# A change to a kernel

A Trainium2 kernel in Tile. Each change is traced through the code before it is run; then its result is given, and at the end why.

## The inputs

From the reference program:

~~~python
D_MODEL = 1024
BATCH = 1
SEQ = 256
DEPTH = 1
D_MIX = D_MODEL
D_CONV = D_MIX // 2
CONV_GROUPS = 8
CONV_GROUP_DIM = D_CONV // CONV_GROUPS
CONV_WIDTH = 3
GDN_HEADS = 4
GDN_HEAD_DIM = (D_MIX - D_CONV) // GDN_HEADS
GDN_WIDTH = GDN_HEADS * GDN_HEAD_DIM
GDN_CONV_WIDTH = 4
GDN_CHUNK = 64
D_FF = 2816
NORM_EPS = 1e-6
D_IN_PROJ = 3 * D_CONV + 4 * GDN_WIDTH + 2 * GDN_HEADS
CONV_DIM = 1024
CONV_KERNEL = 31
N_HEADS = 8
QK_NOPE_DIM = 128
QK_ROPE_DIM = 64
V_HEAD_DIM = 128
Q_LORA_RANK = 384
KV_LORA_RANK = 256
ROPE_THETA = 10000.0
Q_BLOCK = 128
D_FF_2 = 4 * D_MODEL
N_BRANCHES = 2
EPS = 1e-6
IN_WIDTHS = (2 * CONV_DIM, Q_LORA_RANK, KV_LORA_RANK, QK_ROPE_DIM, N_BRANCHES * D_MODEL)
IN_DIM = sum(IN_WIDTHS)
IN_SPLIT = tuple(int(v) for v in np.cumsum(IN_WIDTHS)[:-1])
_drawn_inputs = setup_inputs
def setup_inputs(seed=0):
    out = dict(first_inputs(seed))
    for name, value in second_inputs(seed + 1).items():
        if name != "x":
            out[name + "_2"] = value
    return out
def setup_inputs(seed=0):
    import zlib
    import numpy as np
    out = dict(_drawn_inputs(seed))
    spreads = {}
    factors = {'gdn_A_log': 3.783,
     'gdn_dt_bias': 8.0,
     'gdn_out_norm': 3.848,
     'ffn2_norm': 3.378,
     'b_ada_2': 3.886,
     'g_pre_mix_2': 7.503,
     'g_post_mix_2': 8.0,
     'g_pre_mlp_2': 8.0,
     'g_post_mlp_2': 8.0,
     'conv_b_2': 52.902,
     'conv_norm_g_2': 7.974,
     'conv_norm_b_2': 64.0,
     'q_norm_g_2': 8.0,
     'kv_norm_g_2': 8.0}
    for name, (base, spread) in spreads.items():
        noise = np.random.default_rng([zlib.crc32(name.encode()), seed]).standard_normal(out[name].shape)
        drawn = base * np.exp(spread * noise) if base else spread * noise
        out[name] = __import__('jax').numpy.asarray(drawn.astype(out[name].dtype))
    for name, factor in factors.items():
        out[name] = (out[name] * factor).astype(out[name].dtype)
    return out
~~~

## The kernel

This version passes the check below. Parts that the changes do not touch are left out, as marked.

~~~python
from contextlib import ExitStack
import numpy as np
import concourse.bass as bass
import concourse.tile as tile
from concourse import mybir
from concourse._compat import with_exitstack
F32 = mybir.dt.float32
F32R = mybir.dt.float32r
I32 = mybir.dt.int32
AF = mybir.ActivationFunctionType
ALU = mybir.AluOpType
AX = mybir.AxisListType
D = 1024
EPS = 1e-6
# ... lines 15 to 20 left out
COFF = {}
# ... lines 22 to 36 left out
def make_const():
# ... lines 38 to 44 left out
    v = {
        "ident": r == s, "ind2": r // 64 == np.arange(2)[None, :], "ones": np.ones((128, 1)),
        "maskb": np.concatenate([np.zeros((128, 128)), np.where(r >= s, 0.0, -1e30)], 1),
        "eps": np.full((128, 1), EPS), "invf": np.tile(np.append(invf, 0.0), (128, 1)),
# ... lines 49 to 61 left out
def layout(inputs):
# ... lines 63 to 83 left out
    lat = w[:, 2048:2752].reshape(8, 128, 704).transpose(1, 0, 2)
# ... lines 85 to 101 left out
def block_kernel(ctx: ExitStack, tc: tile.TileContext, W: dict, out: bass.AP, dbg=None):
    nc = tc.nc
    V, S, P, G = nc.vector, nc.scalar, nc.tensor, nc.gpsimd
# ... lines 105 to 110 left out
    natp = pool("nat", 2)
# ... lines 112 to 121 left out
    def C(n):
        o, w = KOFF[n]
        return con[:, o:o + w]
    def col(n, i=0, w=1):
        o, _ = COFF[n]
        return cols[:, o + i:o + i + w]
    ident = C("ident")
    TS = [slice(0, 128), slice(128, 256)]
    HS = [slice(0, 512), slice(512, 1024)]
    def ps():
        return psp.tile([128, 512], F32, name="ps")
    def ph(t=128):
        return ps().rearrange("p (h t) -> p h t", t=t)
    def small(n):
        return sm.tile([128, 8], F32, name="sm")[:, :n]
    lo_eng = [V]
# ... lines 138 to 141 left out
    def weights(name, u):
# ... lines 143 to 146 left out
        S.copy(hi[:, :n], raw[:, :n])
        lo_eng.append(lo_eng.pop(0))
        lo_eng[-1].tensor_tensor(out=lo[:, :n], in0=raw[:, :n], in1=hi[:, :n].bitcast(F32), op=ALU.subtract)
        return hi, lo
    def mm3(o, whi, wlo, x, first=True, last=True, nat=False):
        xh, xl = x
        for i, (a, b) in enumerate(((whi, xh), (whi, xl), (wlo, xh))):
            l, r = (b, a) if nat else (a, b)
# ... lines 155 to 160 stand in the diff
        for b in range(nb // 256):
            p = ph(256)
            for n in range(2):
# ... lines 164 to 196 stand in the diff
    def acc4():
        return [[ps() for _ in range(2)] for _ in range(2)]
    def bcast_row(name):
        n = W[name].shape[1]
        r = rowp.tile([128, D], F32, name="row")
        nc.sync.dma_start(r[:, :n], W[name].to_broadcast([128, n]))
        return r
    def xt_tiles():
        return [xtp.tile([128, 8, 256], F32R, name="x" + n) for n in "hl"]
    def xt_list(x, n=8, k0=0):
        return [(x[0][:, k0 + k, :], x[1][:, k0 + k, :]) for k in range(n)]
    def transpose_split(xn, x, t, n=4, k0=0):
        p = ph()
        for k in range(n):
            P.transpose(p[:, k, :], xn[:, k * 128:(k + 1) * 128], ident)
        split(x[0][:, k0:k0 + n, TS[t]], x[1][:, k0:k0 + n, TS[t]], p[:, :n, :])
    def rstd_of(ss, n, mul):
        r = small(n)
        S.activation(r, ss, AF.Sqrt, scale=mul, bias=C("eps"))
        V.reciprocal(out=r, in_=r)
        return r
    def want_sqrt():
        S.activation(small(1), C("eps"), AF.Sqrt)
    def sumsq(src, junk):
        ss = small(1)
        S.activation(junk, src, AF.Square, accum_out=ss)
        return ss
    def norm_to(x, t, src, r, row, shift=None):
        xn = natp.tile([128, D], F32, name="nat")
        for n in range(2):
            s = HS[n]
# ... lines 228 to 234 stand in the diff
                                   op0=ALU.mult, op1=ALU.add)
    def rms(t):
        j = natp.tile([128, D], F32, name="nat")
        return rstd_of(sumsq(xs[t], j), 1, 1.0 / D)
    xs = []
    for t in range(2):
        a = cst.tile([128, D], F32, name=f"x{t}")
        nc.sync.dma_start(a, W["x"][t])
        xs.append(a)
    nc.scalar.dma_start(con, W["const"])
    row0 = bcast_row("ffn1_norm")
# ... lines 246 to 248 left out
    def ada_gen(pl, u0, u1):
# ... lines 250 to 252 left out
        for u in range(u0, u1):
            raw = load("ada", u, 2048)
            for i in range(2):
                j = pl.tile([128, D], F32, name="adaj")
                V.tensor_tensor_reduce(out=j, in0=raw[:, i * D:i * D + D], in1=crow, op0=ALU.mult, op1=ALU.add,
                                       scale=1.0, scalar=0.0, accum_out=mod[:, 2 * u + i:2 * u + i + 1])
# ... lines 259 to 261 left out
        V.tensor_tensor(out=mod, in0=mod, in1=col("b_ada_2", 0, 48), op=ALU.add)
# ... lines 263 to 266 left out
        for i, (g, o) in enumerate((("g_post_mix_2", 16), ("g_post_mlp_2", 40))):
            V.tensor_tensor(out=modc[:, 16 + i * 8:24 + i * 8], in0=mod[:, o:o + 8], in1=col(g, 0, 8), op=ALU.mult)
        for i, o in enumerate((0, 24)):
            V.tensor_copy(modc[:, 32 + i * 8:40 + i * 8], mod[:, o:o + 8])
        p = ps()
        P.transpose(p[:48, :128], modc, ident)
# ... lines 273 to 275 left out
        yield
    def mod_row(i):
# ... lines 278 to 296 stand in the diff
                    in_pair(j, t)
                    gh, gl = tiles()
                    split(gh, gl, t)
# ... lines 300 to 314 stand in the diff
                p = ps()
# ... lines 316 to 356 stand in the diff
    def hcol(a):
        return a.unsqueeze(2).to_broadcast([128, 4, 128])
    def mm4(lhs, rhs, tr=False, n=128):
        p = ph(n)
        for h in range(4):
            if tr:
                P.transpose(p[:, h, :], lhs(h), ident)
# ... lines 364 to 370 stand in the diff
        def mh(t=128):
            return m2.tile([128, 512], F32, name="m2").rearrange("p (h t) -> p h t", t=t)
# ... lines 373 to 383 left out
        zs = [mh() for _ in range(2)]
        ba = nar("ba", 8)
        def use_z(t, i, p):
            S.activation(zs[t][:, i * 2:i * 2 + 2, :], p[:, :256].rearrange("p (h d) -> p h d", d=128), AF.Silu)
# ... lines 388 to 394 stand in the diff
        Dn, DT = [mh(), mh()], [mh(), mh()]
        def decays():
            S.activation(beta, ba[:, :, 0:4], AF.Exp, scale=-1.0)
            V.tensor_scalar(out=beta, in0=beta, scalar1=1.0, scalar2=None, op0=ALU.add)
            V.reciprocal(out=beta, in_=beta)
            V.tensor_tensor(out=sp, in0=ba[:, :, 4:8], in1=sml[:, 4:8].unsqueeze(1).to_broadcast([128, 2, 4]), op=ALU.add)
            V.tensor_scalar(out=t0, in0=sp, scalar1=-1.0, scalar2=None, op0=ALU.mult)
            V.tensor_tensor(out=t0, in0=t0, in1=sp, op=ALU.max)
            S.activation(t0, t0, AF.Exp, scale=-1.0)
            V.tensor_scalar(out=t1, in0=t0, scalar1=1.0, scalar2=None, op0=ALU.add)
# ... lines 405 to 421 left out
            for c in range(2):
                p = mm4(lambda h: gc[:, c, h:h + 1].to_broadcast([128, 128]), lambda h: ident)
                for h in range(4):
                    g1 = gc[:, c, h:h + 1]
# ... lines 426 to 444 left out
        def padded():
            pd = padp.tile([128, 260], F32, name="pad")
            G.memset(pd[:, 0:3], 0.0)
            return pd
        qkv = {n: mxp.tile([128, 4, 256], F32, name="T" + n) for n in "kqv"}
        qT, kT, vT = qkv["q"], qkv["k"], qkv["v"]
        def qkv_fill(n):
            u0, w0 = {"k": (8, 4), "q": (6, 0), "v": (10, 8)}[n]
            for u in range(2):
                def use(b, p):
                    for i in range(2):
                        pd = padded()
                        S.copy(pd[:, 3:259], p[:, i, :])
# ... lines 458 to 484 stand in the diff
            yield
            for c in range(2):
                p = mm4(lambda h: kT[:, h, cs[c]], lambda h: kT[:, h, cs[c]])
                V.tensor_tensor(out=Dn[c], in0=p, in1=Dn[c], op=ALU.mult)
            yield
            for c in range(2):
                L = Dn[c]
                p = mm4(lambda h: L[:, h, :], None, True)
                x = mh()
                S.copy(x, p)
                Xm.append(x)
# ... lines 496 to 506 left out
            for l in range(1, 7):
                b = 1 << l
                ms = []
                for c in range(2):
# ... lines 511 to 515 left out
                    ms.append(m1)
                yield
                for c in range(2):
# ... lines 519 to 521 left out
                    for a, d, e in ((Tm[c], p, 0), (Ym[c], q, 1)):
                        V.tensor_tensor(out=half4(a, l, e), in0=half4(a, l, e), in1=d.rearrange("p h (n b) -> p h n b", b=b),
                                        op=ALU.subtract)
# ... lines 525 to 531 stand in the diff
                V.tensor_tensor(out=b, in0=p, in1=hcol(beta[:, c, :]), op=ALU.mult)
                bv.append(b)
            yield
            for c in range(2):
                p = mm4(lambda h: kT[:, h, cs[c]], lambda h: qT[:, h, cs[c]])
                V.tensor_tensor(out=DT[c], in0=p, in1=DT[c], op=ALU.mult)
            p = mm4(lambda h: kT[:, h, cs[0]], None, True)
            kd = mh()
# ... lines 540 to 565 left out
            def norm(c):
                o = os_[c]
                sq = mh()
# ... lines 569 to 591 left out
        rc = nar("rc", 8)
        def conv_fill():
            for u in range(2):
                cc = mh(256)
                pds = []
                def use_cc(b, p):
                    S.copy(cc, p)
                def use_ch(b, p):
                    for i in range(2):
                        pd = padded()
                        V.tensor_tensor(out=pd[:, 3:259], in0=p[:, i, :], in1=cc[:, i, :], op=ALU.mult)
                        taps(pd, 3, "conv_short_w", u * 2 + i, yc[:, u * 2 + i, :])
                def use_cb(b, p):
                    y = yc[:, u * 2:u * 2 + 2, :]
# ... lines 606 to 621 stand in the diff
                G.tensor_copy(rx[:, c, :].rearrange("p (g e) -> p g e", e=64),
                              rc[:, c, u * 4:u * 4 + 4].unsqueeze(2).to_broadcast([128, 4, 64]))
            p = ph(256)
            for i in range(2):
                for c in range(2):
                    P.matmul(out=p[:, i, cs[c]], lhsT=rx[:, c, i * 128:i * 128 + 128], rhs=ident, start=True, stop=True)
            for i in range(2):
                k = u * 2 + i
# ... lines 630 to 665 stand in the diff
        X, fn, gs, sh = X3
        residual(t, acc, 0.5)
        j = natp.tile([128, D], F32, name="nat")
        s1 = sumsq(xs[t], j)
        V.tensor_tensor(out=xs[t], in0=xs[t], in1=fn, op=ALU.mult)
        s2 = sumsq(xs[t], j)
        r1 = rstd_of(s1, 1, 1.0 / D)
        f = small(1)
        V.tensor_tensor(out=f, in0=r1, in1=r1, op=ALU.mult)
# ... lines 675 to 685 stand in the diff
        def mh(t=256):
            return m2.tile([128, 512], F32, name="n2").rearrange("p (h t) -> p h t", t=t)
# ... lines 688 to 691 left out
        ang, rn = [mh()[:, 0, 0:64].rearrange("p (t d) -> p t d", d=32) for _ in range(2)]
        def rotary():
            V.tensor_copy(pos, posi)
            for t in range(2):
                V.tensor_scalar(out=ang[:, t, :], in0=C("invf")[:, 0:32], scalar1=pos[:, t:t + 1], scalar2=None, op0=ALU.mult)
# ... lines 697 to 707 left out
            V.tensor_scalar(out=rn, in0=rn, scalar1=-1.0, scalar2=float(np.pi / 2), op0=ALU.mult, op1=ALU.add)
            S.activation(cos, rn, AF.Sin)
        def rope(o, src, t, h):
            def tb(a):
                return a[:, t, :].unsqueeze(1).unsqueeze(1).to_broadcast([128, h, 2, 32])
            a = m2.tile([128, 512], F32, name="n2")[:, :h * 64].rearrange("p (h e d) -> p h e d", e=2, d=32)
# ... lines 714 to 721 stand in the diff
        Lt = xt_tiles()
        LL = xt_list(Lt, 5)
        krT = mxp.tile([128, 2, 256], F32, name="krT")
        rotary()
        lw = [(weights("lat", 0), 3), (weights("lat", 1), 3), (weights("lat2", 0), 2)]
        lat = []
        for t in range(2):
            a, b = ps(), ps()
            lat.append((a, b))
            k = 0
            for (hi, lo), kk in lw:
                for i in range(kk):
                    for p, o, w in ((a, 0, 384), (b, 384, 320)):
# ... lines 735 to 751 stand in the diff
            S.copy(krT[:, :, t * 128:t * 128 + 128], p[:, 0:256].rearrange("p (e t) -> p e t", t=128))
        uc = mxp.tile([128, 8, 256], F32, name="uc")
        pads = {}
        def glu_fill(j):
            sg = mh()
            def use_b(b, p):
                S.activation(sg, p, AF.Sigmoid)
            def use_a(b, p):
                for i in range(2):
                    pd = padp.tile([128, 286], F32, name="pad2")
# ... lines 762 to 769 stand in the diff
                    yield
                acc = ps()[:, :256]
                for k in range(31):
                    src = pads[c][:, k:k + 256]
                    w = col("conv_w_2", c * 31 + k)
                    if k == 0:
                        V.tensor_scalar(out=acc, in0=src, scalar1=w, scalar2=col("conv_b_2", c), op0=ALU.mult, op1=ALU.add)
                    else:
                        V.scalar_tensor_tensor(out=uc[:, c, :] if k == 30 else acc, in0=src, scalar=w, in1=acc,
                                               op0=ALU.mult, op1=ALU.add)
                    if k % n == n - 1:
                        yield
            yield
        O = []
        scale = 1.0 / float(np.sqrt(192.0))
        qT, kT = [mxp.tile([128, 4, 256], F32, name=n) for n in ("qT", "kT")]
        vn = mxp.tile([128, 2, 512], F32, name="vn")
# ... lines 787 to 792 stand in the diff
                    s = slice(k * 256, k * 256 + 256)
# ... lines 794 to 805 stand in the diff
                for n in range(2):
                    for k in range(2):
# ... lines 808 to 831 stand in the diff
                                               op1=ALU.max, scale=1.0, scalar=-3e38, accum_out=mx[:, e:e + 1])
                    V.tensor_scalar(out=mx, in0=mx, scalar1=-scale, scalar2=None, op0=ALU.mult)
                    for e in range(2):
                        S.activation(s[:, e, :], s[:, e, :], AF.Exp, bias=mx[:, e:e + 1], scale=scale, accum_out=sm_[:, e:e + 1])
# ... lines 836 to 849 stand in the diff
                    h = hp * 2 + e
                    hs = slice(h * 128, h * 128 + 128)
                    P.matmul(out=p[:, e, 0:128], lhsT=vn[:, 0, hs], rhs=pa[:, e, 0:128], start=True, stop=True)
                    P.matmul(out=p[:, e, 128:256], lhsT=vn[:, 0, hs], rhs=pa[:, e, 128:256], start=True, stop=False)
                    P.matmul(out=p[:, e, 128:256], lhsT=vn[:, 1, hs], rhs=pb[:, e, :], start=False, stop=True)
                k = g * 4 + hp * 2
                split(O[0][:, k:k + 2, :], O[1][:, k:k + 2, :], p)
                yield
        ga, gb = [mxp.tile([128, 8, 256], F32, name=n) for n in ("ga", "gb")]
# ... lines 859 to 866 stand in the diff
            for c in range(8):
                s = uc[:, c, :]
                if sq:
                    s = mh()[:, 0, :]
                    S.activation(s, uc[:, c, :], AF.Square)
                P.matmul(out=st, lhsT=ones_r, rhs=s, start=c == 0, stop=c == 7)
            return st
        Yx = []
        def ln_work():
# ... lines 876 to 884 left out
            S.activation(rs, p, AF.Sqrt, scale=1.0 / D, bias=C("eps"))
            V.reciprocal(out=rs, in_=rs)
            yield
            Yx.extend(xt_tiles())
            for c in range(0, 8, 2):
                u2 = uc[:, c:c + 2, :]
                V.tensor_tensor(out=u2, in0=u2, in1=rs.unsqueeze(1).to_broadcast([128, 2, 256]), op=ALU.mult)
                for i in (c, c + 1):
# ... lines 893 to 920 stand in the diff
            s = slice(u * 2, u * 2 + 2)
            def use_y(b, p):
# ... lines 923 to 933 stand in the diff
        V.tensor_tensor(out=s0, in0=s0, in1=s1, op=ALU.add)
        r = rstd_of(s0, 1, 1.0 / D)
        y = natp.tile([128, D], F32, name="nat")
        for n in range(2):
            s = HS[n]
            V.scalar_tensor_tensor(out=y[:, s], in0=acc[n], scalar=r, in1=gp[:, s], op0=ALU.mult, op1=ALU.mult)
            V.tensor_tensor(out=xs[t][:, s], in0=y[:, s], in1=xs[t][:, s], op=ALU.add)
# ... lines 941 to 967 stand in the diff
        def use(t, i, p):
# ... lines 969 to 977 stand in the diff
           for n, a in arrays.items()}
# ... lines 979 to 981 left out
def kernel(**inputs):
    import concourse.bacc as bacc
    from concourse.bass_utils import run_bass_kernel_spmd
# ... lines 985 to 989 left out
~~~

## The check

Each version is built for the chip and then run in the instruction-level simulator with its race detector on. The run must end, and the outputs must be finite and agree with the reference within bounds. A version can fail by a data race, a semaphore race, a deadlock, NaN or inf, wrong values, a read of memory that it has not written, or a refusal by the build. The simulator fills memory that was never written with NaN and refuses most reads of bytes that still belong to an earlier tile. Tile gives a tile its slot at its first write; tiles of one tag take their slots in the order in which the code first writes them, while other ready work may be reordered; a deadlock over slots is found when the kernel is built.

## Change 1, to the kernel above

~~~diff
--- before.py
+++ after.py
@@ -155,6 +155,22 @@
             P.matmul(out=o, lhsT=l, rhs=r, start=first and i == 0, stop=last and i == 2)
     def tok(x, t):
         return x[0][:, TS[t]], x[1][:, TS[t]]
+    deferred, workers = [], []
+    def later(n, fn):
+        deferred.append([n, fn])
+    def flush():
+        while deferred:
+            deferred.pop(0)[1]()
+    def tick():
+        for d in deferred:
+            d[0] -= 1
+        while deferred and deferred[0][0] <= 0:
+            deferred.pop(0)[1]()
+        for g in workers:
+            next(g, None)
+    def drain(g):
+        for _ in g:
+            pass
     def t_unit(name, u, X, nb=256, consume=None):
         hi, lo = weights(name, u)
         nk = len(X)
@@ -164,33 +180,34 @@
                 for k in range(nk):
                     s = slice(k * nb + b * 256 + n * 128, k * nb + b * 256 + n * 128 + 128)
                     mm3(p[:, n, :], hi[:, s], lo[:, s], X[k], k == 0, k == nk - 1)
-                if n == 0:
-                    yield
-            consume(b, p)
-            yield
+                    if k == 3 and nk == 8:
+                        tick()
+                if n == 1:
+                    consume(b, p)
+                tick()
     def n_half(acc, w, X, t, first, last):
         for n in range(2):
             for k in range(len(X)):
                 s = slice(k * 1024 + n * 512, k * 1024 + n * 512 + 512)
                 mm3(acc[n], w[0][:, s], w[1][:, s], tok(X[k], t), first and k == 0, last and k == len(X) - 1, nat=True)
+            tick()
     def n_acc(acc, name, u, X, first, last):
         w = weights(name, u)
         for t in range(2):
             n_half(acc[t], w, X, t, first, last)
-            yield
-    def n_tail(acc, items, finish, first=False):
+    def n_tail(acc, items, fin, first=False):
         ws = [weights(name, u) for name, u, _ in items]
-        for t in range(2):
-            for i, (_, _, X) in enumerate(items):
-                n_half(acc[t], ws[i], X, t, first and i == 0, i == len(items) - 1)
-            finish(t)
-    def drain(g):
-        for _ in g:
-            pass
-    def weave(fill, work, n=1):
-        for _ in fill:
-            for _ in range(n):
-                next(work, None)
+        for i, (_, _, X) in enumerate(items):
+            n_half(acc[0], ws[i], X, 0, first and i == 0, i == len(items) - 1)
+        g = fin(0, acc[0])
+        next(g)
+        for i, (_, _, X) in enumerate(items):
+            if i == len(items) - 1:
+                drain(g)
+            n_half(acc[1], ws[i], X, 1, first and i == 0, i == len(items) - 1)
+        g = fin(1, acc[1])
+        next(g)
+        return g
     def split(hi, lo, src):
         S.copy(hi, src)
         V.tensor_tensor(out=lo, in0=src, in1=hi.bitcast(F32), op=ALU.subtract)
@@ -228,7 +245,9 @@
             V.scalar_tensor_tensor(out=xn[:, s], in0=src[:, s], scalar=r, in1=row[:, s], op0=ALU.mult, op1=ALU.mult)
             if shift is not None:
                 V.tensor_tensor(out=xn[:, s], in0=xn[:, s], in1=shift[:, s], op=ALU.add)
-            transpose_split(xn[:, s], x, t, 4, n * 4)
+        yield
+        for n in range(2):
+            transpose_split(xn[:, HS[n]], x, t, 4, n * 4)
     def residual(t, acc, scale):
         for n in range(2):
             V.scalar_tensor_tensor(out=xs[t][:, HS[n]], in0=acc[n], scalar=scale, in1=xs[t][:, HS[n]],
@@ -278,19 +297,18 @@
         r = rowp.tile([128, D], F32, name="row")
         nc.sync.dma_start(r, modr[i:i + 1, :].to_broadcast([128, D]))
         return r
-    def ffn_like(n_out, pairs, in_pair, lead, finish, ada=None, hold=3, nlead=1):
+    def ffn_like(n_out, pairs, in_pair, lead, fin, ada=None, hold=3, nlead=1):
         with ExitStack() as es:
             fa = es.enter_context(tc.tile_pool(name="fa", bufs=3))
             fg = es.enter_context(tc.tile_pool(name="fg", bufs=8))
-            acc = None
-            todo = []
             def tiles():
                 return [fg.tile([128, 2, 256], F32R, name="fg") for _ in range(2)]
+            gs = [tiles() for _ in range(nlead)]
+            lead(gs, fa)
+            acc = acc4()
+            todo = []
             for j in range(pairs):
                 if j < nlead:
-                    if j == 0:
-                        gs = [tiles() for _ in range(nlead)]
-                        lead(gs, fa)
                     gh, gl = gs[j]
                 else:
                     t = fa.tile([128, 2, 256], F32, name="fa")
@@ -300,15 +318,15 @@
                 if ada is not None:
                     for _ in range(2 if j % 3 == 1 else 1):
                         next(ada, None)
-                if acc is None:
-                    acc = acc4()
                 todo.append((n_out, j, [(gh[:, n, :], gl[:, n, :]) for n in range(2)]))
-                if j >= nlead and len(todo) > (hold if j == pairs - 1 else 1):
-                    while len(todo) > (hold if j == pairs - 1 else 1):
-                        nm, u, X2 = todo.pop(0)
-                        drain(n_acc(acc, nm, u, X2, u == 0, False))
-            n_tail(acc, todo, lambda t: finish(t, acc[t]))
-    def lead_units(names, XL, n, consume):
+                while j >= nlead and len(todo) > 1 and todo[0][1] < pairs - hold:
+                    flush()
+                    nm, u, X2 = todo.pop(0)
+                    n_acc(acc, nm, u, X2, u == 0, False)
+            if ada is not None:
+                drain(ada)
+            return n_tail(acc, todo, fin)
+    def lead_units(names, XL, n, consume, g1):
         ws = [weights(*u) for u in names]
         for t in range(2):
             for i, (hi, lo) in enumerate(ws):
@@ -316,41 +334,48 @@
                 for k in range(8):
                     s = slice(k * n, k * n + n)
                     mm3(p[:, :n], hi[:, s], lo[:, s], tok(XL[k], t), k == 0, k == 7, nat=True)
+                    if k == 3:
+                        tick()
                 consume(t, i, p)
-    def ffn(name, XL, finish, u0, u1):
+                tick()
+            if t == 0:
+                drain(g1)
+    def ffn(name, XL, fin, g1, u0, u1):
         with ExitStack() as es:
             ada = ada_gen(es.enter_context(tc.tile_pool(name="ada", bufs=1)), u0, u1)
-            ffn_body(name, XL, finish, ada)
-    def ffn_body(name, XL, finish, ada):
-        def in_pair(j, t):
-            drain(t_unit(name + "_in", j, XL, consume=lambda b, p: S.activation(t, p, AF.Silu)))
-            drain(t_unit(name + "_in", 11 + j, XL,
-                         consume=lambda b, p: V.tensor_tensor(out=t, in0=p, in1=t, op=ALU.mult)))
-            if j == 10:
-                want_sqrt()
-        def lead(gs, fa):
-            tmp = {}
-            def use(t, i, p):
-                if i % 2 == 0:
-                    a = tmp[t] = fa.tile([128, 2, 256], F32, name="fa").rearrange("p a b -> p (a b)")
-                    S.activation(a[:, :256], p[:, :256], AF.Silu)
-                else:
-                    a = tmp[t]
-                    V.tensor_tensor(out=a[:, :256], in0=p[:, :256], in1=a[:, :256], op=ALU.mult)
-                    transpose_split(a, gs[i // 2], t, 2)
-            lead_units([(name + "_in", i // 2 + 11 * (i % 2)) for i in range(2 * len(gs))], XL, 256, use)
-        ffn_like(name + "_out", 11, in_pair, lead, finish, ada)
+            def in_pair(j, t):
+                t_unit(name + "_in", j, XL, consume=lambda b, p: S.activation(t, p, AF.Silu))
+                t_unit(name + "_in", 11 + j, XL,
+                       consume=lambda b, p: V.tensor_tensor(out=t, in0=p, in1=t, op=ALU.mult))
+                if j == 10:
+                    want_sqrt()
+            def lead(gs, fa):
+                tmp = {}
+                def use(t, i, p):
+                    if i % 2 == 0:
+                        a = tmp[t] = fa.tile([128, 2, 256], F32, name="fa").rearrange("p a b -> p (a b)")
+                        S.activation(a[:, :256], p[:, :256], AF.Silu)
+                    else:
+                        a = tmp[t]
+                        V.tensor_tensor(out=a[:, :256], in0=p[:, :256], in1=a[:, :256], op=ALU.mult)
+                        later(2, lambda: transpose_split(a, gs[i // 2], t, 2))
+                lead_units([(name + "_in", i // 2 + 11 * (i % 2)) for i in range(2 * len(gs))], XL, 256, use, g1)
+            return ffn_like(name + "_out", 11, in_pair, lead, fin, ada)
+    def to_ffn(scale, norm):
+        st = []
+        def fin(t, acc):
+            if t == 0:
+                st.extend([xt_tiles(), bcast_row(norm)])
+            residual(t, acc, scale)
+            yield from norm_to(st[0], t, xs[t], rms(t), st[1])
+        return st, fin
     X = xt_tiles()
     want_sqrt()
-    for t in range(2):
-        norm_to(X, t, xs[t], rms(t), row0)
-    X1 = []
-    def finish1(t, acc):
-        if t == 0:
-            X1.extend([xt_tiles(), bcast_row("mix_norm")])
-        residual(t, acc, 0.5)
-        norm_to(X1[0], t, xs[t], rms(t), X1[1])
-    ffn("ffn1", xt_list(X), finish1, 0, 12)
+    drain(norm_to(X, 0, xs[0], rms(0), row0))
+    g1 = norm_to(X, 1, xs[1], rms(1), row0)
+    next(g1)
+    X1, fin = to_ffn(0.5, "mix_norm")
+    g1 = ffn("ffn1", xt_list(X), fin, g1, 0, 12)
     dump("h1", xs[0])
     def bh(ap):
         return ap.unsqueeze(1).to_broadcast([128, 4, 128])
@@ -364,7 +389,7 @@
             else:
                 P.matmul(out=p[:, h, :], lhsT=lhs(h), rhs=rhs(h), start=True, stop=True)
         return p
-    def mixer1(es, XL, finish):
+    def mixer1(es, XL, fin, g1):
         mxp = es.enter_context(tc.tile_pool(name="mx", bufs=1))
         m2 = es.enter_context(tc.tile_pool(name="m2", bufs=10))
         padp = es.enter_context(tc.tile_pool(name="pad", bufs=2))
@@ -388,7 +413,7 @@
             V.tensor_copy(ba[:, t, i * 4:i * 4 + 4], p[:, 256:260])
             if i:
                 G.tensor_tensor(out=zs[t], in0=zs[t], in1=bh(rowg), op=ALU.mult)
-        lead_units([("mix_z", 0), ("mix_z", 1)], XL, 260, use_z)
+        lead_units([("mix_z", 0), ("mix_z", 1)], XL, 260, use_z, g1)
         beta, sp, t0, t1, t2, u1 = [nar(n) for n in ("beta", "sp", "t0", "t1", "t2", "u1")]
         gc, egc, nbe = nar("gc"), nar("egc"), nar("nbe")
         kdec = mxp.tile([128, 4], F32, name="kdec")
@@ -458,27 +483,30 @@
                         dst = qkv[n][:, u * 2 + i, :]
                         taps(pd, 4, "gdn_conv_w", w0 + u * 2 + i, dst)
                         S.activation(dst, dst, AF.Silu)
-                yield from t_unit("mix_t", u0 + u, XL, consume=use)
+                t_unit("mix_t", u0 + u, XL, consume=use)
         cs = TS
         rk, rq = nar("rk"), nar("rq")
         def l2(T, r):
+            sqs = [mh(256), mh(256)]
+            for i in range(2):
+                S.activation(sqs[i], T[:, i * 2:i * 2 + 2, :], AF.Square)
+            yield
             stat = ps()
-            for h in range(0, 4, 2):
-                sq = mh(256)
-                S.activation(sq, T[:, h:h + 2, :], AF.Square)
-                for e in range(2):
-                    for c in range(2):
-                        o = c * 4 + h + e
-                        P.matmul(out=stat[:, o:o + 1], lhsT=sq[:, e, cs[c]], rhs=C("ones"), start=True, stop=True)
+            for h in range(4):
+                for c in range(2):
+                    P.matmul(out=stat[:, c * 4 + h:c * 4 + h + 1], lhsT=sqs[h // 2][:, h % 2, cs[c]], rhs=C("ones"),
+                             start=True, stop=True)
             rv = r.rearrange("p c h -> p (c h)")
             S.activation(rv, stat[:, :8], AF.Sqrt, bias=C("eps"))
             V.reciprocal(out=rv, in_=rv)
+            yield
         Tm = [mxp.tile([128, 4, 128], F32, name=f"T{c}") for c in range(2)]
         Ym = [mxp.tile([128, 4, 128], F32, name=f"Y{c}") for c in range(2)]
         Xm, bv = [], []
         def inverse():
-            l2(kT, rk)
-            yield
+            while "k" not in have:
+                yield
+            yield from l2(kT, rk)
             for c in range(2):
                 p = mm4(lambda h: rk[:, c, h:h + 1].to_broadcast([128, 128]), lambda h: ident)
                 V.tensor_tensor(out=kT[:, :, cs[c]], in0=p, in1=kT[:, :, cs[c]], op=ALU.mult)
@@ -525,7 +553,9 @@
                 yield
         def gdn(Y):
             vn = [vT[:, :, cs[c]] for c in range(2)]
-            l2(qT, rq)
+            while "v" not in have:
+                yield
+            yield from l2(qT, rq)
             for c in range(2):
                 p = mm4(lambda h: vT[:, h, cs[c]], None, True)
                 b = mh()
@@ -606,16 +636,20 @@
                     V.tensor_tensor(out=y, in0=p, in1=y, op=ALU.mult)
                     sq = mh(256)
                     S.activation(sq, y, AF.Square)
-                    st = ps().rearrange("p (c g) -> p c g", g=4)[:, 0:2, :]
-                    for i in range(2):
-                        for c in range(2):
-                            P.matmul(out=st[:, c, i * 2:i * 2 + 2], lhsT=sq[:, i, cs[c]], rhs=C("ind2"), start=True, stop=True)
-                    r = rc[:, :, u * 4:u * 4 + 4]
-                    S.activation(r, st, AF.Sqrt, scale=1.0 / 64, bias=C("eps"))
-                    V.reciprocal(out=r, in_=r)
-                yield from t_unit("mix_t", 2 + u, XL, consume=use_cc)
-                yield from t_unit("mix_t", 4 + u, XL, consume=use_ch)
-                yield from t_unit("mix_t", u, XL, consume=use_cb)
+                    def stats():
+                        st = ps().rearrange("p (c g) -> p c g", g=4)[:, 0:2, :]
+                        for i in range(2):
+                            for c in range(2):
+                                P.matmul(out=st[:, c, i * 2:i * 2 + 2], lhsT=sq[:, i, cs[c]], rhs=C("ind2"),
+                                         start=True, stop=True)
+                        r = rc[:, :, u * 4:u * 4 + 4]
+                        S.activation(r, st, AF.Sqrt, scale=1.0 / 64, bias=C("eps"))
+                        V.reciprocal(out=r, in_=r)
+                    later(2, stats)
+                    later(4, lambda: conv_out(Y, u))
+                t_unit("mix_t", 2 + u, XL, consume=use_cc)
+                t_unit("mix_t", 4 + u, XL, consume=use_ch)
+                t_unit("mix_t", u, XL, consume=use_cb)
         def conv_out(Y, u):
             rx = mh(256)
             for c in range(2):
@@ -630,36 +664,36 @@
                 V.scalar_tensor_tensor(out=yc[:, k, :], in0=p[:, i, :], scalar=col("conv_out_norm", k), in1=yc[:, k, :],
                                        op0=ALU.mult, op1=ALU.mult)
             split(Y[0][:, u * 2:u * 2 + 2, :], Y[1][:, u * 2:u * 2 + 2, :], yc[:, u * 2:u * 2 + 2, :])
-        weave(qkv_fill("k"), decays())
-        inv = inverse()
-        weave(qkv_fill("q"), inv)
-        weave(qkv_fill("v"), inv)
+        have = set()
+        Yt = []
+        def run_all():
+            yield from decays()
+            yield from inverse()
+            yield from gdn(Yt)
+        work = run_all()
+        workers.append(work)
+        for n in "kqv":
+            qkv_fill(n)
+            have.add(n)
         Y = xt_tiles()
+        Yt.extend(Y)
         YL = xt_list(Y)
-        work = (x for g in (inv, gdn(Y)) for x in g)
-        weave(conv_fill(), work)
-        for u in range(2):
-            conv_out(Y, u)
+        conv_fill()
+        flush()
         acc = acc4()
-        weave(n_acc(acc, "mix_out", 0, YL[0:2], True, False), work, 2)
-        weave(n_acc(acc, "mix_out", 1, YL[2:4], False, False), work, 2)
+        n_acc(acc, "mix_out", 0, YL[0:2], True, False)
         drain(work)
+        workers.remove(work)
         want_sqrt()
-        n_tail(acc, [("mix_out", 2, YL[4:6]), ("mix_out", 3, YL[6:8])], lambda t: finish(t, acc[t]))
-    def to_ffn(scale, norm):
-        st = []
-        def finish(t, acc):
-            if t == 0:
-                st.extend([xt_tiles(), bcast_row(norm)])
-            residual(t, acc, scale)
-            norm_to(st[0], t, xs[t], rms(t), st[1])
-        return st, finish
+        return n_tail(acc, [("mix_out", u, YL[u * 2:u * 2 + 2]) for u in range(1, 4)], fin)
     with ExitStack() as es:
         X2, fin = to_ffn(1.0, "ffn2_norm")
-        mixer1(es, xt_list(X1[0]), fin)
+        lo_eng[:] = [G]
+        g1 = mixer1(es, xt_list(X1[0]), fin, g1)
+        lo_eng[:] = [V]
     dump("h2", xs[1])
     X3 = []
-    def finish3(t, acc):
+    def fin3(t, acc):
         if t == 0:
             X3.append(xt_tiles())
             X3.extend([bcast_row("final_norm"), mod_row(0), mod_row(4)])
@@ -675,11 +709,11 @@
         V.tensor_tensor(out=f, in0=f, in1=s2, op=ALU.mult)
         r2 = rstd_of(f, 1, 1.0 / D)
         V.tensor_tensor(out=r2, in0=r2, in1=r1, op=ALU.mult)
-        norm_to(X, t, xs[t], r2, gs, sh)
+        yield from norm_to(X, t, xs[t], r2, gs, sh)
         V.tensor_scalar(out=xs[t], in0=xs[t], scalar1=r1, scalar2=None, op0=ALU.mult)
-    ffn("ffn2", xt_list(X2[0]), finish3, 12, 24)
+    g1 = ffn("ffn2", xt_list(X2[0]), fin3, g1, 12, 24)
     dump("h3", xs[0])
-    def mixer2(es, XL, finish):
+    def mixer2(es, XL, fin, g1):
         mxp = es.enter_context(tc.tile_pool(name="my", bufs=1))
         m2 = es.enter_context(tc.tile_pool(name="n2", bufs=4))
         padp = es.enter_context(tc.tile_pool(name="pad2", bufs=3))
@@ -714,8 +748,8 @@
             b = m2.tile([128, 512], F32, name="n2")[:, :h * 64].rearrange("p (h e d) -> p h e d", e=2, d=32)
             V.tensor_tensor(out=a, in0=src, in1=tb(cos), op=ALU.mult)
             V.tensor_tensor(out=b, in0=src, in1=tb(sin), op=ALU.mult)
-            G.tensor_tensor(out=o[:, :, 0, :], in0=a[:, :, 0, :], in1=b[:, :, 1, :], op=ALU.subtract)
-            G.tensor_tensor(out=o[:, :, 1, :], in0=a[:, :, 1, :], in1=b[:, :, 0, :], op=ALU.add)
+            V.tensor_tensor(out=o[:, :, 0, :], in0=a[:, :, 0, :], in1=b[:, :, 1, :], op=ALU.subtract)
+            V.tensor_tensor(out=o[:, :, 1, :], in0=a[:, :, 1, :], in1=b[:, :, 0, :], op=ALU.add)
         rows = rowp.tile([128, D], F32, name="row")
         nc.sync.dma_start(rows[:, 0:384], W["q_norm_g_2"].to_broadcast([128, 384]))
         nc.sync.dma_start(rows[:, 384:640], W["kv_norm_g_2"].to_broadcast([128, 256]))
@@ -735,17 +769,25 @@
                         s = slice(i * 704 + o, i * 704 + o + w)
                         mm3(p[:, :w], hi[:, s], lo[:, s], tok(XL[k], t), k == 0, k == 7, nat=True)
                     k += 1
+                    tick()
+            if t == 0:
+                drain(g1)
         def lat_norm(t):
-            for p, o, n, k0 in ((lat[t][0], 0, 384, 0), (lat[t][1], 384, 256, 3)):
+            xns = []
+            for p, o, n in ((lat[t][0], 0, 384), (lat[t][1], 384, 256)):
                 xn = natp.tile([128, D], F32, name="nat")
                 r = rstd_of(sumsq(p[:, :n], xn[:, :n]), 1, 1.0 / n)
                 V.scalar_tensor_tensor(out=xn[:, :n], in0=p[:, :n], scalar=r, in1=rows[:, o:o + n], op0=ALU.mult, op1=ALU.mult)
-                transpose_split(xn, Lt, t, n // 128, k0)
+                xns.append(xn)
             kr = m2.tile([128, 512], F32, name="n2")
             G.memset(kr[:, 64:192], 0.0)
             rope(kr[:, 0:64].rearrange("p (h e d) -> p h e d", h=1, e=2),
                  lat[t][1][:, 256:320].rearrange("p (h e d) -> p h e d", h=1, e=2), t, 1)
-            G.tensor_copy(kr[:, 192:256], kr[:, 0:64])
+            V.tensor_copy(kr[:, 192:256], kr[:, 0:64])
+            for _ in range(4):
+                yield
+            transpose_split(xns[0], Lt, t, 3, 0)
+            transpose_split(xns[1], Lt, t, 2, 3)
             p = ps()
             for e in range(2):
                 P.transpose(p[:, e * 128:e * 128 + 128], kr[:, e * 128:e * 128 + 128], ident)
@@ -762,8 +804,8 @@
                     G.memset(pd[:, 0:30], 0.0)
                     V.tensor_tensor(out=pd[:, 30:286], in0=p[:, i, :], in1=sg[:, i, :], op=ALU.mult)
                     pads[j * 2 + i] = pd
-            yield from t_unit("glu", 4 + j, XL, consume=use_b)
-            yield from t_unit("glu", j, XL, consume=use_a)
+            t_unit("glu", 4 + j, XL, consume=use_b)
+            t_unit("glu", j, XL, consume=use_a)
         def conv_work(n):
             for c in range(8):
                 while c not in pads:
@@ -787,6 +829,11 @@
         qrT = mxp.tile([128, 2, 256], F32, name="qrT")
         def qk_fill(g):
             w = weights("uq_r", g)
+            def qrt(t, qr):
+                p = ph()[:, 0:2, :]
+                for k in range(2):
+                    P.transpose(p[:, k, :], qr[:, k * 128:k * 128 + 128], ident)
+                S.copy(qrT[:, :, TS[t]], p)
             for t in range(2):
                 p = ps()[:, :256]
                 for k in range(3):
@@ -794,12 +841,9 @@
                     mm3(p, w[0][:, s], w[1][:, s], tok(LL[k], t), k == 0, k == 2, nat=True)
                 qr = m2.tile([128, 512], F32, name="n2")[:, :256]
                 rope(qr.rearrange("p (h e d) -> p h e d", e=2, d=32), p.rearrange("p (h e d) -> p h e d", e=2, d=32), t, 4)
-                yield
-                p = ph()[:, 0:2, :]
-                for k in range(2):
-                    P.transpose(p[:, k, :], qr[:, k * 128:k * 128 + 128], ident)
-                S.copy(qrT[:, :, TS[t]], p)
-            yield from t_unit("uq_n", g, LL[0:3], 512, lambda b, p: S.copy(qT[:, b * 2:b * 2 + 2, :], p))
+                later(4, lambda t=t, qr=qr: qrt(t, qr))
+            tick()
+            t_unit("uq_n", g, LL[0:3], 512, lambda b, p: S.copy(qT[:, b * 2:b * 2 + 2, :], p))
             w = weights("ukv", g)
             for b in range(2):
                 p = ph(256)
@@ -808,24 +852,26 @@
                         s = slice(k * 1024 + b * 256 + n * 128, k * 1024 + b * 256 + n * 128 + 128)
                         mm3(p[:, n, :], w[0][:, s], w[1][:, s], LL[3 + k], k == 0, k == 1)
                 S.copy(kT[:, b * 2:b * 2 + 2, :], p)
-            yield
+                tick()
             for t in range(2):
                 p = ps()
                 for k in range(2):
                     s = slice(k * 1024 + 512, k * 1024 + 1024)
                     mm3(p, w[0][:, s], w[1][:, s], tok(LL[3 + k], t), k == 0, k == 1, nat=True)
                 S.copy(vn[:, t, :], p)
-            yield
-        def attn_fill(g):
-            for hp in range(2):
-                pT = []
+                tick()
+            flush()
+        def attn(g):
+            def scores(hp):
+                buf = natp.tile([128, D], F32, name="nat")
+                res = []
                 for t in range(2):
                     nk = 128 * (t + 1)
                     p = ph(256)[:, :, :nk]
                     for e in range(2):
                         P.matmul(out=p[:, e, :], lhsT=qT[:, hp * 2 + e, TS[t]], rhs=kT[:, hp * 2 + e, :nk], start=True, stop=False)
                         P.matmul(out=p[:, e, :], lhsT=qrT[:, hp, TS[t]], rhs=krT[:, e, :nk], start=False, stop=True)
-                    s = mh()[:, :, :nk]
+                    s = buf[:, t * 256:t * 256 + 2 * nk].rearrange("p (e k) -> p e k", e=2)
                     mx, sm_ = small(2), small(2)
                     for e in range(2):
                         V.tensor_tensor_reduce(out=s[:, e, :], in0=p[:, e, :], in1=C("maskb")[:, 256 - nk:], op0=ALU.add,
@@ -836,14 +882,24 @@
                     V.reciprocal(out=sm_, in_=sm_)
                     for e in range(2):
                         V.tensor_scalar(out=s[:, e, :], in0=s[:, e, :], scalar1=sm_[:, e:e + 1], scalar2=None, op0=ALU.mult)
-                    pT.append(s)
+                    res.append(s)
+                return res, buf[:, 768:1024].rearrange("p (e q) -> p e q", e=2)
+            nxt = scores(0)
+            for hp in range(2):
+                pT, pb = nxt
+                yield
+                yield
+                yield
+                if hp == 0:
+                    nxt = scores(1)
                     yield
-                pa, pb = mh(), mh(128)[:, 0:2, :]
+                pa = mh()
                 for dst, s, k in ((pa[:, :, TS[0]], pT[0], 0), (pa[:, :, TS[1]], pT[1], 0), (pb, pT[1], 1)):
                     p = ph()[:, 0:2, :]
                     for e in range(2):
                         P.transpose(p[:, e, :], s[:, e, TS[k]], ident)
                     S.copy(dst, p)
+                yield
                 yield
                 p = ph(256)
                 for e in range(2):
@@ -859,8 +915,8 @@
         def gate_fill(i):
             g = (ga, gb)[i]
             for u in range(4):
-                yield from t_unit("gates", i * 4 + u, XL,
-                                  consume=lambda b, p: S.activation(g[:, u * 2:u * 2 + 2, :], p, AF.Sigmoid))
+                t_unit("gates", i * 4 + u, XL,
+                       consume=lambda b, p: S.activation(g[:, u * 2:u * 2 + 2, :], p, AF.Sigmoid))
         ones_r = C("ones").to_broadcast([128, 128])
         def chan_mean(sq):
             st = ps()[:, :256]
@@ -893,28 +949,44 @@
                     S.activation(uc[:, i, :], uc[:, i, :], AF.Silu, scale=col("conv_norm_g_2", i), bias=col("conv_norm_b_2", i))
                 split(Yx[0][:, c:c + 2, :], Yx[1][:, c:c + 2, :], u2)
             yield
-        def chain(*gens):
-            for g in gens:
-                yield from g
-        conv = conv_work(4)
-        lo_eng[:] = [G, V]
-        drain(glu_fill(0))
-        lat_norm(0)
-        lat_norm(1)
-        weave(chain(glu_fill(1), qk_fill(0), glu_fill(2)), conv, 1)
-        O.extend(xt_tiles())
-        OL = xt_list(O)
         def out_fill():
             for u in range(4):
                 def use_o(b, p):
                     V.tensor_tensor(out=gb[:, u * 2:u * 2 + 2, :], in0=p, in1=gb[:, u * 2:u * 2 + 2, :], op=ALU.mult)
-                yield from t_unit("attn_out", u, OL, consume=use_o)
-        weave(chain(attn_fill(0), glu_fill(3), qk_fill(1), attn_fill(1), gate_fill(1), out_fill()), conv, 1)
+                t_unit("attn_out", u, OL, consume=use_o)
+        conv = conv_work(3)
+        lats = [lat_norm(0), lat_norm(1)]
+        for g in lats:
+            workers.append(g)
+        glu_fill(0)
+        for g in lats:
+            drain(g)
+            workers.remove(g)
+        workers.append(conv)
+        glu_fill(1)
+        qk_fill(0)
+        O.extend(xt_tiles())
+        OL = xt_list(O)
+        at = attn(0)
+        workers.append(at)
+        glu_fill(2)
+        glu_fill(3)
+        drain(at)
+        workers.remove(at)
+        qk_fill(1)
+        at = attn(1)
+        workers.append(at)
+        gate_fill(1)
+        drain(at)
+        workers.remove(at)
+        out_fill()
         drain(conv)
-        lo_eng[:] = [V]
+        workers.remove(conv)
         ln = ln_work()
-        weave(gate_fill(0), ln)
+        workers.append(ln)
+        gate_fill(0)
         drain(ln)
+        workers.remove(ln)
         Z = xt_tiles()
         ZL = xt_list(Z)
         for u in range(4):
@@ -923,11 +995,11 @@
                 V.tensor_tensor(out=ga[:, s, :], in0=p, in1=ga[:, s, :], op=ALU.mult)
                 V.tensor_tensor(out=ga[:, s, :], in0=gb[:, s, :], in1=ga[:, s, :], op=ALU.add)
                 split(Z[0][:, s, :], Z[1][:, s, :], ga[:, s, :])
-            drain(t_unit("conv_out", u, xt_list(Yx), consume=use_y))
+            t_unit("conv_out", u, xt_list(Yx), consume=use_y)
         want_sqrt()
         acc = acc4()
-        drain(n_acc(acc, "w_out", 0, ZL[0:2], True, False))
-        n_tail(acc, [("w_out", u, ZL[u * 2:u * 2 + 2]) for u in range(1, 4)], lambda t: finish(t, acc[t]))
+        n_acc(acc, "w_out", 0, ZL[0:2], True, False)
+        return n_tail(acc, [("w_out", u, ZL[u * 2:u * 2 + 2]) for u in range(1, 4)], fin)
     def post(t, acc, gp, dst=None):
         j = natp.tile([128, D], F32, name="nat")
         s0, s1 = sumsq(acc[0], j[:, HS[0]]), sumsq(acc[1], j[:, HS[1]])
@@ -941,27 +1013,30 @@
             if dst is not None:
                 nc.sync.dma_start(dst[TS[t], s], xs[t][:, s])
     X4 = []
-    def finish4(t, acc):
+    def fin4(t, acc):
         if t == 0:
             X4.append(xt_tiles())
             X4.extend([mod_row(2), mod_row(1), mod_row(5)])
         X, gp, gs, sh = X4
         post(t, acc, gp)
-        norm_to(X, t, xs[t], rms(t), gs, sh)
+        yield from norm_to(X, t, xs[t], rms(t), gs, sh)
     with ExitStack() as es:
-        mixer2(es, xt_list(X3[0]), finish4)
+        lo_eng[:] = [G]
+        g1 = mixer2(es, xt_list(X3[0]), fin4, g1)
+        lo_eng[:] = [V]
     dump("x3", xs[0])
     gp2 = []
-    def finish5(t, acc):
+    def fin5(t, acc):
         if t == 0:
             gp2.append(mod_row(3))
         post(t, acc, gp2[0], out)
+        yield
     XL = xt_list(X4[0])
     def mlp_in(j, t):
         def use(b, p):
             S.activation(t, p, AF.Relu)
             S.activation(t, t, AF.Square)
-        drain(t_unit("mlp_in", j, XL, consume=use))
+        t_unit("mlp_in", j, XL, consume=use)
         if j == 15:
             want_sqrt()
     def mlp_lead(gs, fa):
@@ -969,9 +1044,9 @@
             a = fa.tile([128, 2, 256], F32, name="fa").rearrange("p a b -> p (a b)")
             S.activation(a[:, :256], p[:, :256], AF.Relu)
             S.activation(a[:, :256], a[:, :256], AF.Square)
-            transpose_split(a, gs[i], t, 2)
-        lead_units([("mlp_in", i) for i in range(len(gs))], XL, 256, use)
-    ffn_like("mlp_out", 16, mlp_in, mlp_lead, finish5, nlead=2)
+            later(2, lambda: transpose_split(a, gs[i], t, 2))
+        lead_units([("mlp_in", i) for i in range(len(gs))], XL, 256, use, g1)
+    ffn_like("mlp_out", 16, mlp_in, mlp_lead, fin5, nlead=2)
 _SHAPE = (1, 256, 1024)
 def build(nc, arrays, dbg=None):
     aps = {n: nc.dram_tensor(f"in_{n}", a.shape, mybir.dt.from_np(a.dtype), kind="ExternalInput").ap()
~~~

### Trace

1. Hunks, in order.
- `later/flush/tick/drain`: host-side deferral lists. They touch no memory.
- `t_unit`, `n_half`, `n_acc`, `n_tail`: plain calls that tick; the finish becomes a generator with its transposes after a yield.
- `norm_to`: yields between the `nat` writes and `transpose_split`.
- `ffn_like`, `lead_units`, `ffn`: lead is hoisted, `g1` is drained after t=0, `ada` is drained, and lead transposes go through `later(2, ...)`.
- `mixer1`: `l2` is a generator holding two `m2` tiles; `have`; `stats` and `conv_out` are deferred; there is one worker; `lo_eng` is G.
- `fin3`, `fin4`, `fin5`: generators.
- `mixer2`: rope and kr copy move to V; `lat_norm` is a generator; `qrt` is deferred; probabilities sit in one `nat` tile; workers replace the weaves.
- mlp: lead transposes are deferred.

2. `n_tail` and `g1`. `g = fin(0, acc[0]); next(g)` runs the residual and the `xn` writes. `drain(g)` before the last item emits the transposes for t=0. `fin(1)` then leaves one `nat` tile live. In `lead_units`, t=0 reads only `TS[0]` columns, and `drain(g1)` at `if t == 0` emits the `TS[1]` writes before t=1 reads them. No other `nat` tile is taken in that stretch. This closes.

3. `ffn` pools. Does `ada_gen` outlive its pool? `drain(ada)` stands before `n_tail`, inside the `ExitStack`. `fin3` calls `mod_row` from `n_tail`, after that drain. This closes.

4. `later(2, lambda: transpose_split(a, gs[i // 2], t, 2))` in `ffn`. Which a, i, t does it see? All three are parameters or locals of one call of `use`, so each call has its own cells. The last deferral is registered at t=1, i=1, and the tick after `consume` leaves 1. The next `t_unit` tick runs it, before `n_acc`, which is also preceded by `flush()`. The mlp lead has the same form: `a`, `i`, `t` belong to `use`. This closes.

5. `qrt` in `qk_fill`: `lambda t=t, qr=qr: qrt(t, qr)` binds at creation, and `flush()` ends `qk_fill` before `attn` reads `qrT`. Live `n2` tiles at the second rope are qr0, qr1, a, b: four of four. This fits.

6. `conv_fill`. The loop is `for u in range(2):` in the body of `conv_fill`; `use_cb(b, p)` takes no u, so `u` inside it is the cell of `conv_fill`. `stats` reads `u` in `rc[:, :, u * 4:u * 4 + 4]`, and `later(4, lambda: conv_out(Y, u))` evaluates `u` only when run. Does it run while u is still 0?
Trip u=0: the third unit, `t_unit("mix_t", u, XL, consume=use_cb)`, calls `consume` at n=1 and registers [2, stats], [4, conv_out]. The `tick()` after it leaves 1 and 3. The loop ends and u becomes 1.
Trip u=1, unit `mix_t` 3 with `use_cc`: the tick at n=0, k=3 gives 0 and 2, so `stats` runs. `sq` is the local of the first call, hence the u=0 squares, but r is `rc[:, :, 4:8]`. The tick after n=0 leaves 1. The tick at n=1, k=3 gives 0, so `conv_out(Y, 1)` runs.

7. What `conv_out(Y, 1)` reads at that point. `rx` is built from `rc[:, c, 4:8]`, just written by `stats`. The loop then has k = 2 and 3: `V.scalar_tensor_tensor(out=yc[:, k, :], in0=p[:, i, :], ..., in1=yc[:, k, :])`. Who writes `yc[:, 2:4, :]`? The printed writers are `taps(..., yc[:, u * 2 + i, :])` in `use_ch`, with u=1 for these slices, and `use_cb` with u=1. Both come in the second and third units of trip u=1, later in the code than this read. `use_ch` for u=0 wrote only slices 0 and 1. The allocation line of `yc` is left out, but no printed line fills slices 2 and 3 earlier. Tile records dependencies from earlier accesses, so it will not hold this read for a later write. The tile has had its slot since the u=0 write, so no slot wait holds the read either. The bytes are NaN fill or those of an earlier tile.

8. The rest of this fault. At u=1, `use_cb` registers again, and both run with u=1 (`flush()` at the latest). `conv_out(Y, 0)` is never called, so `Y[0][:, 0:2, :]` and `Y[1][:, 0:2, :]` have no writer among the conv lines, yet `n_acc(acc, "mix_out", 0, YL[0:2], True, False)` reads exactly those. This second unwritten read comes later. Neither depends on the schedule.

9. Does the build stop first? `lat_norm` in mixer2: the first tick starts both generators. `lat_norm(0)` holds two `nat` tiles over its four yields, and `lat_norm(1)` wants two more with `natp` at 2. Its `xn` writes must wait until the t=0 transposes, which are later in the code. Those transposes need `ps` slots and the t=0 `xn`, neither of which comes from `lat_norm(1)`. The `kr` tiles and `sg` need `n2` slots: kr0, kr1 live, a and b released by the rope. Blocked first writes of tag `nat` and `sm` do not hold the transposes, since other ready work may go ahead. No cycle is seen.

10. mixer1 slots: `m2` has 10; zs, Dn, DT take six, Xm two, and level temporaries two, with cc, sq and rx waiting on temporaries whose readers lie in the worker. Lines of the inverse and gdn are left out, so this total cannot be closed; no printed line shows a cycle. The worker order is sound: `while "k" not in have: yield` and `while "v" not in have: yield` guard the reads of kT, vT and qT.

11. Engines: `lo_eng[:] = [G]` makes GpSimd subtract `raw` and `hi`, both SBUF. Rope moved to V reads and writes SBUF; `lat[t][1]` in PSUM is read by V, which is legal. In `scores`, s for t=0 covers columns 0..255, t=1 covers 256..767, pb covers 768..1023: disjoint, within 1024. These close.

12. Weighing. The certain fault is the late-bound `u`: `conv_out(Y, 1)` reads `yc[:, 2:4, :]` before any write, and later `YL[0:2]` is read with no writer. A slot deadlock in the partly hidden pools is only possible. Should the uninitialised bytes be plain NaN fill, the read itself comes first. Forecast: the run stops on a read of memory not written by this tile.

Verdict before the run: it reads memory that it has not written, or goes out of bounds (chance of passing: 3 in 100).

### Result

The version read memory that it had not written, or went out of bounds.

~~~text
RuntimeError: Attempt to read data for sbuf tensor yc_2086 (id: 240) accessed memory that's potentially conflicting with
  - fg_1501 (line 305, id: 159)
  - fg_1653 (line 305, id: 173)
~~~

## Trying a fix

Steps 6 to 8 found this fault: the refused read of yc_2086 is that of slice 2, whose bytes still belong to fg_1501 and fg_1653. A repair can bind `u` at registration in both deferred calls; the other printed deferrals already own their values.

~~~diff
--- before.py
+++ after.py
@@ -637,5 +637,5 @@
                     sq = mh(256)
                     S.activation(sq, y, AF.Square)
-                    def stats():
+                    def stats(u=u):
                         st = ps().rearrange("p (c g) -> p c g", g=4)[:, 0:2, :]
                         for i in range(2):
@@ -647,5 +647,5 @@
                         V.reciprocal(out=r, in_=r)
                     later(2, stats)
-                    later(4, lambda: conv_out(Y, u))
+                    later(4, lambda u=u: conv_out(Y, u))
                 t_unit("mix_t", 2 + u, XL, consume=use_cc)
                 t_unit("mix_t", 4 + u, XL, consume=use_ch)
~~~

With the defaults, `stats` and `conv_out` of trip 0 work on half 0 of `rc`, `yc` and `Y`, and `flush()` completes half 1 before `n_acc` reads `YL[0:2]`. Tile counts and their order stay the same, and the failing version already built, so a new slot deadlock is unlikely. A later fault in mixer2 or the left-out gdn lines, hidden by this early stop, remains the main risk. Chance of passing: 86 in 100.

The patched version passed the check.

The pass confirms that binding `u` at registration cures the fault; the patched version was not run on a chip. The deferral, the ticks and the workers of the change all stay, and no order is added. That the refused read is of slice 2 follows from the code, as the message names the tensors and no slice. Neither patched line was tested alone.

## Why change 1 failed

The deciding rule is Python's, and the code shows it: a closure looks up a name when it is called, while a default argument is fixed when the function is created. Before the change, `stats` ran inline in `use_cb`, and `conv_out(Y, u)` was called with the current `u` in a loop after all of `conv_fill`.

A chip would be harmed (not run): `conv_out(Y, 0)` is never called, so no printed line fills the `Y` columns 0:2 that the first `mix_out` unit reads through `YL[0:2]`.

The trace in hindsight. Steps 6 and 7 decided it, and the tick counts of step 6 recount correctly. The result settles the doubt in step 7 whether the bytes were NaN fill or another tile's: they were those of `fg` tiles. The second fault, in step 8, the missing `conv_out(Y, 0)`, is absent from the patched version, where both values of `u` are bound. That version's pass also settles, for the build, the slot doubts of steps 9, 10 and 12. Step 7 rested in part on the left-out allocation of `yc`, and step 10 on left-out lines of the inverse and gdn.

To carry over. When work inside a Python loop is moved into a deferred callback, list each name it reads, find which function owns that name, and count ticks to see whether the loop has advanced before the callback runs.
